# A change to a kernel

A Trainium2 kernel in Tile. Each change is traced through the code before it is run; then its result is given, and at the end why.

## The inputs

From the reference program:

~~~python
D_MODEL = 1024
BATCH = 1
SEQ = 1024
DEPTH = 1
EPS = 1e-6
NEG_INF = -1e30
Q_BLOCK = 128
MLA_HEADS = 8
MLA_NOPE = 64
MLA_ROPE = 32
MLA_V = 64
MLA_Q_RANK = 384
MLA_KV_RANK = 256
ROPE_THETA = 10000.0
NSA_HEADS = 8
NSA_KV_HEADS = 2
NSA_REP = NSA_HEADS // NSA_KV_HEADS
NSA_DH = 64
L_CMP = 32
D_CMP = 16
CMP_HID = 128
L_SEL = 64
N_SEL = 16
W_WIN = 512
D_MIX = MLA_HEADS * MLA_V + NSA_HEADS * NSA_DH
NSA_KV = NSA_KV_HEADS * NSA_DH
D_IN = MLA_Q_RANK + MLA_KV_RANK + MLA_ROPE + NSA_HEADS * NSA_DH + 6 * NSA_KV + 3 * NSA_HEADS
D_FF = 2816
CONV_W = 3
kernel_name = 'mla_nsa_hybrid_convffn'
_drawn_inputs = setup_inputs
def setup_inputs(seed: int = 0) -> dict:
    key = jax.random.key(seed)
    ks = jax.random.split(key, 20)
    f32 = jnp.float32
    L = DEPTH
    def nrm(k, shape, fan_in):
        return jax.random.normal(k, shape, f32) * (fan_in ** -0.5)
    def gain(k, shape):
        return 1.0 + 0.01 * jax.random.normal(k, shape, f32)
    return {
        'x': jax.random.normal(ks[0], (BATCH, SEQ, D_MODEL), f32),
        'attn_norm': gain(ks[1], (L, D_MODEL)),
        'w_in': nrm(ks[2], (L, D_MODEL, D_IN), D_MODEL),
        'q_norm': gain(ks[3], (L, MLA_Q_RANK)),
        'kv_norm': gain(ks[4], (L, MLA_KV_RANK)),
        'w_uq': nrm(ks[5], (L, MLA_Q_RANK, MLA_HEADS * (MLA_NOPE + MLA_ROPE)), MLA_Q_RANK),
        'w_ukv': nrm(ks[6], (L, MLA_KV_RANK, MLA_HEADS * (MLA_NOPE + MLA_V)), MLA_KV_RANK),
        'cmp_pos_k': 0.1 * jax.random.normal(ks[7], (L, L_CMP, NSA_DH), f32),
        'cmp_pos_v': 0.1 * jax.random.normal(ks[8], (L, L_CMP, NSA_DH), f32),
        'cmp_k_w1': nrm(ks[9], (L, L_CMP, NSA_DH, CMP_HID), L_CMP * NSA_DH),
        'cmp_k_w2': nrm(ks[10], (L, CMP_HID, NSA_DH), CMP_HID),
        'cmp_v_w1': nrm(ks[11], (L, L_CMP, NSA_DH, CMP_HID), L_CMP * NSA_DH),
        'cmp_v_w2': nrm(ks[12], (L, CMP_HID, NSA_DH), CMP_HID),
        'w_o': nrm(ks[13], (L, D_MIX, D_MODEL), D_MIX),
        'ffn_norm': gain(ks[14], (L, D_MODEL)),
        'w_up': nrm(ks[15], (L, D_MODEL, 2 * D_FF), D_MODEL),
        'conv_w': nrm(ks[16], (L, CONV_W, 2 * D_FF), CONV_W),
        'conv_b': 0.01 * jax.random.normal(ks[17], (L, 2 * D_FF), f32),
        'w_down': nrm(ks[18], (L, D_FF, D_MODEL), D_FF),
        'final_norm': gain(ks[19], (D_MODEL,)),
    }
def setup_inputs(seed=0):
    import zlib
    import numpy as np
    out = dict(_drawn_inputs(seed))
    spreads = {}
    factors = {'attn_norm': 8.0,
     'q_norm': 8.0,
     'kv_norm': 8.0,
     'cmp_pos_k': 8.0,
     'ffn_norm': 32.247,
     'conv_b': 32.195,
     'final_norm': 32.258,
     'cmp_pos_v': 8.0}
    for name, (base, spread) in spreads.items():
        noise = np.random.default_rng([zlib.crc32(name.encode()), seed]).standard_normal(out[name].shape)
        drawn = base * np.exp(spread * noise) if base else spread * noise
        out[name] = jnp.asarray(drawn.astype(out[name].dtype))
    for name, factor in factors.items():
        out[name] = (out[name] * factor).astype(out[name].dtype)
    return out
~~~

## The kernel

This version passes the check below. Parts that the changes do not touch are left out, as marked.

~~~python
from contextlib import ExitStack
import numpy as np
import concourse.bass as bass
import concourse.tile as tile
from concourse import mybir
from concourse._compat import with_exitstack
F32 = mybir.dt.float32
F32R = mybir.dt.float32r
AF = mybir.ActivationFunctionType
OP = mybir.AluOpType
AX = mybir.AxisListType.X
PSUM = bass.MemoryType.PSUM
DRAM = bass.MemoryType.DRAM
P = 128
T = 1024
DM = 1024
NQ = T // P
KD = DM // P
RANK_Q, RANK_KV = 384, 256
NF = 2816 // P
# ... lines 21 to 26 left out
C_AN, C_QN, C_KVN, C_FN, C_ON = 0, 8, 11, 13, 21
C_CW, C_CB = 29, 29 + 3 * 2 * NF
C_PK = C_CB + 2 * NF
C_PV = C_PK + 32
C_QS = C_PV + 32
C_SL = C_QS + 4
NPRM = C_SL + 8
NS = 37
NW = 3
# ... lines 36 to 41 stand in the diff
    nc = tc.nc
    sb = ctx.enter_context(tc.tile_pool(name="sb", bufs=1))
    ps = ctx.enter_context(tc.tile_pool(name="ps", bufs=1, space=PSUM))
    dr = ctx.enter_context(tc.tile_pool(name="dr", bufs=1, space=DRAM))
    uid = [0]
    def nm(s):
        uid[0] += 1
        return f"{s}{uid[0]}"
    def big(shape, dt=F32, name="s"):
        return sb.tile(shape, dt, name=nm(name), tag="s", bufs=NS)
    def half(shape, dt=F32, name="h"):
        return sb.tile(shape, dt, name=nm(name), tag="h", bufs=NH)
    def const(shape, dt=F32, name="c"):
        return sb.tile(shape, dt, name=name, bufs=1)
    def wide(shape, dt=F32, name="wt"):
# ... lines 57 to 67 left out
    load = nc.sync.dma_start
    move = nc.sync.dma_start
# ... lines 70 to 77 left out
    def split(x, he="act", le="pool", new=big):
        hi, lo = new(list(x.shape), F32R, "hi"), new(list(x.shape), F32R, "lo")
        if he == "act":
            act(hi, x, AF.Copy)
        else:
            dve.tensor_copy(hi, x)
        sub(le, lo, x, hi)
        return hi, lo
    def split_g(x, g):
        hi, lo = big(list(x.shape), F32R, "hi"), big(list(x.shape), F32R, "lo")
        act(hi, x, AF.Copy, scale=g)
        dve.scalar_tensor_tensor(lo, x, g, f(hi), op0=OP.mult, op1=OP.subtract)
        return hi, lo
    prm = const([P, NPRM], name="prm")
    nc.scalar.dma_start(prm[:, :C_CW], io["prm"][:, :C_CW])
# ... lines 93 to 96 left out
    def col(c, n=1):
        return prm[:, c:c + n]
    def load_w(ap, shape):
        w = sb.tile(shape, F32, name=nm("w"), tag="w", bufs=NW)
        with tc.issue_after(turn[load]):
            load(w, ap)
        return w
# ... lines 104 to 106 left out
    def later(n, fn):
        pend.append((clock[0] + n, fn))
    def tick():
        clock[0] += 1
        run_now = [x for x in pend if x[0] <= clock[0]]
        pend[:] = [x for x in pend if x[0] > clock[0]]
        for _, fn in run_now:
            fn()
    def flush():
        while pend:
            tick()
    turn = {}
    def sumsq(acc, x, first, e=None):
        if first:
            act(acc, x, AF.Square)
            return
        s = big(list(x.shape), name="sq")
        act(s, x, AF.Square)
        (e or pool).tensor_tensor(out=acc, in0=s, in1=acc, op=OP.add)
    def rms_cols(accs, n):
        cs = []
        count = accs[0].shape[-1] // P
        for c in range(0, count, 4):
            w = min(4, count - c)
            b = psB()
            for k in range(w):
                for i, acc in enumerate(accs):
                    step = mm(b[:, k:k + 1], acc[:, (c + k) * P:(c + k + 1) * P], ones[:, 0:1],
                              start=i == 0, stop=i == len(accs) - 1)
                    turn["rms"] = step.ins
            v, t = [small([P, 4], n_, 2)[:, :w] for n_ in ("rmv", "rmt")]
            r = small([P, 4], "rmr", 10)[:, :w]
# ... lines 139 to 148 stand in the diff
        for c in range(0, len(cs), 4):
            w = min(4, len(cs) - c)
            b = psB()
# ... lines 152 to 157 stand in the diff
        for c in range(n):
            mm(outs[c], wh, hs[c], start=start, stop=False)
            mm(outs[c], wh, ls[c], start=False, stop=False)
        for c in range(n):
            mm(outs[c], wl, hs[c], start=False, stop=stop)
    def evac_scaled(outs, scale, rs, name="z"):
        t = big([P, T], name=name)
        for c in range(2):
            dve.scalar_tensor_tensor(t[:, c * 512:(c + 1) * 512], outs[c], scale, rs[:, c * 512:(c + 1) * 512],
                                     op0=OP.mult, op1=OP.mult)
        return t
    def distance(shape, pattern, base, name, new):
        d = new(shape, name=name)
        pool.iota(d, pattern=pattern, base=base, channel_multiplier=1, allow_small_or_imprecise_dtypes=True)
        return d
    def mask_into(d, op, lim):
        m = big(list(d.shape), name="m")
        pool.tensor_scalar(m, d, lim, BIG, op0=op, op1=OP.mult)
        pool.tensor_tensor(out=d, in0=d, in1=m, op=OP.add)
    M_KC, M_VC, M_KS, M_KW, M_QN, M_CQ, M_CKV = 0, 1, 2, 3, 4, 8, 11
    xh, xl = [], []
    sq = big([P, T], name="ssq")
    rs_x = big([P, T], name="rsx")
    first_w = [{} for _ in range(3)]
    warm = psB()
    act(sq[:, 0:1], ones[:, 0:1], AF.Copy)
# ... lines 184 to 191 left out
    def first_weights(m, k0, n, new, new_parts, e, dma):
        t, w = new([P, n, P], name="w0"), new_parts([P, 2, n, P], F32R, "w0p")
        in_turn(dma, t, io["w_in"][m][:, k0:k0 + n])
        def parts():
            act(w[:, 0], t, AF.Copy)
# ... lines 197 to 200 left out
    def x_tile(k, s):
        n = s.stop - s.start
        x = big([P, n], name="x")
        in_turn(load, x, io["xT"][k * P:(k + 1) * P, s])
        def parts():
            h, l = split_g(x, col(C_AN + k))
            for c in range(0, n, 512):
                xh[k].append(h[:, c:c + 512])
                xl[k].append(l[:, c:c + 512])
# ... lines 210 to 212 left out
    for k in range(KD):
        xh.append([])
        xl.append([])
    parts, squares = [], []
    for k in range(KD):
# ... lines 218 to 261 left out
    qn_d = dr.tile([P, 4, T], F32, name="qnd")
    move(ksw_d[0], ks_t)
    class Dense:
        def __init__(self, ap, done, mw=P):
            self.ap, self.done, self.mw = ap, done, mw
        def prep(self):
            self.w = split(load_w(self.ap, [P, KD, self.mw]), new=wide)
        def run(self):
            wh, wl = self.w
            a = psA()
            o = [a[:self.mw, 0], a[:self.mw, 1]]
            for k in range(KD):
                mm3(o, wh[:, k], wl[:, k], xh[k], xl[k], k == 0, k == KD - 1)
                tick()
            self.done(o)
# ... lines 277 to 287 left out
    def compress(src, pos0, w1n, w2n, put, t0):
        st = {}
# ... lines 290 to 304 left out
        def first():
            b = psB()
            for j in range(16):
                mm(b[:, :126], st["w1"][j // 8][:, j % 8], st["bt"][j // 8][:, j % 8].rearrange("p g n -> p (g n)"),
                   start=j == 0, stop=j == 15)
            st["hid"] = hid = half([P, 2, 63], name="hid")
            act(hid.rearrange("p g n -> p (g n)"), b[:, :126], AF.Gelu_apprx_tanh)
# ... lines 312 to 332 left out
    k_d = dr.tile([8, 2, 64, T], F32, name="kd")
# ... lines 334 to 342 left out
    def split_rows(t, n, le="dve", new=wide):
# ... lines 344 to 389 left out
    class Values:
        def prep(self):
            self.w = [split(load_w(io["w_v"][:, 4 * j:4 * j + 4], [P, 4, 256])) for j in range(2)]
        def run(self):
            for i in range(NQ):
                b = psB()
                c, s = i // 4, slice(i % 4 * P, (i % 4 + 1) * P)
                for k in range(KD):
                    vh, vl = self.w[k // 4][0][:, k % 4], self.w[k // 4][1][:, k % 4]
                    mm(b[:, :256], xh[k][c][:, s], vh, start=k == 0, stop=False)
                    mm(b[:, :256], xh[k][c][:, s], vl, start=False, stop=False)
                    mm(b[:, :256], xl[k][c][:, s], vh, start=False, stop=k == KD - 1)
                act(vsw[i // 4][:, i % 4], b[:, :256], AF.Copy, scale=rc_x[i])
                tick()
                tick()
# ... lines 405 to 412 left out
    items += latent("kv", M_CKV, 2, RANK_KV, C_KVN)
    for j, fn in enumerate(weights("q", io["w_uq"], 3, 768)):
# ... lines 415 to 422 left out
    def mask_sel():
        dist["sel"] = d_sel = distance([P, T], [[-1, T]], T - P, "dsel", big)
# ... lines 425 to 429 left out
    def proj(n, m, scale):
        w, L = wts[n], lat[n]
        a = psA()
        o = [a[:, 0], a[:, 1]]
        xs = L["parts"]
        for k in range(len(xs)):
            mm3(o, w[k][0][:, m * P:(m + 1) * P], w[k][1][:, m * P:(m + 1) * P], halves(xs[k][0]), halves(xs[k][1]),
                k == 0, k == len(xs) - 1)
            tick()
        return evac_scaled(o, scale, L["rs"], name="pr")
    vm = [big([P, 2, 512], name="v") for _ in range(4)]
    def mla_value(i):
        b = psB()
        s = slice(i * P, (i + 1) * P)
        ckv = lat["kv"]["parts"]
        for k in range(2):
            wh, wl = wts["kv"][k]
            mm(b, ckv[k][0][:, s], wh[:, 512:1024], start=k == 0, stop=False)
            mm(b, ckv[k][0][:, s], wl[:, 512:1024], start=False, stop=False)
            mm(b, ckv[k][1][:, s], wh[:, 512:1024], start=False, stop=k == 1)
        act(vm[i // 2][:, i % 2], b, AF.Copy, scale=lat["kv"]["rc"][i])
        tick()
    def put_rows(t, dst, m, le, new=wide):
        for j, t in enumerate(split_rows(t, P, le, new)):
            move(dst[2 * m:2 * m + 2, j, 0:64, :], f(t))
    def put_rope(t, m):
        for j, t in enumerate(split_rows(t, P)):
            move(q_d[4 * m:4 * m + 4, j, 64:96, :], f(t))
    for j, fn in enumerate(weights("kv", io["w_ukv"], 2, 1024)):
        later(4 + 3 * j, fn)
    for m in range(4):
        t = proj("q", m, -MLA_SCALE)
        later(1, lambda t=t, m=m: put_rows(t, q_d, m, "pool" if m % 2 else "dve"))
    for m in range(2):
        t = proj("q", 4 + m, -MLA_SCALE)
        later(2, lambda t=t: rotate(t, P))
        later(9, lambda t=t, m=m: put_rope(t, m))
    kd = {}
    def dup(j, g):
        t = sb.tile([P, T], F32, name=nm("kw"), tag="w", bufs=NW)
        for q in range(2):
            load(t[64 * q:64 * q + 64], ksw_d[j][64 * g:64 * g + 64])
        kd[j, g] = split(t)
# ... lines 473 to 484 stand in the diff
        if used["act"] + ca <= used["dve"] + cd:
            act(o, b, AF.Copy)
            used["act"] += ca
        else:
            dve.tensor_copy(o, b)
            used["dve"] += cd
    class Unit:
        def __init__(self, rows, value, sink):
            self.rows, self.value, self.sink = rows, value, sink
            self.pt = {}
            self.nb = [r["n"] // P for r in rows]
        def products(self, y):
            r = self.rows[y]
# ... lines 498 to 502 left out
            for j, (lh, rh) in enumerate(passes):
                for s in range(seg):
                    mm(a[:, s, :w], lh, rh[:, s * w:(s + 1) * w], start=j == 0, stop=j == len(passes) - 1)
        def soften(self, y):
            r = self.rows[y]
            n, seg = r["n"], r["seg"]
            r["p"] = p = big([P, n], name="p")
            low = small([P, 1], "low", 8)
            dve.tensor_tensor_reduce(out=p.rearrange("p (a b) -> p a b", a=seg), in0=r["a"][:, :seg, :n // seg],
                                     in1=r["d"].rearrange("p (a b) -> p a b", a=seg), scale=r["scale"], scalar=TOP,
                                     op0=OP.add, op1=OP.min, accum_out=low)
            act(p, p, AF.Exp, bias=low, scale=-1.0, accum_out=r["total"])
            used["dve"] += 0.1 + n * 1.04e-3
            used["act"] += 0.3 + n * 0.83e-3
        def turn(self, y, q):
# ... lines 518 to 522 left out
            for k in range(n):
                nc.tensor.transpose(b[:, k * P:(k + 1) * P], self.rows[y]["p"][:, (4 * q + k) * P:(4 * q + k + 1) * P],
                                    ident)
            if (x, q) not in self.pt:
                self.pt[x, q] = big([P, 4, 2, P], name="pt")
# ... lines 528 to 542 left out
    def attend(groups):
        rows, pre, at = [], {}, {}
        for group in groups:
# ... lines 546 to 551 left out
            for u, extra in group:
                first = len(rows) + order.index((u, 0))
                final = len(rows) + order.index((u, 3))
                for d, fn in extra:
                    if d == "end":
                        at.setdefault(final + LAG + PARTS + 1, []).append(fn)
                    else:
                        (pre if d <= 0 else at).setdefault(max(0, first + d), []).append(fn)
            rows += order
        end = len(rows)
        n = 0
        while n < end + LAG + PARTS + 1 or any(k >= n for k in at):
            t = rows[n - LAG] if 0 <= n - LAG < end else None
            for fn in pre.pop(n, []):
                fn()
            if n < end:
                u, y = rows[n]
# ... lines 569 to 573 left out
            if t:
                t[0].turn(t[1], 1)
                if t[1] == 3:
                    for part in range(PARTS):
                        at.setdefault(n + 1 + part, []).insert(
                            0, lambda v=t[0], part=part: v.values(part, PARTS))
            for fn in at.pop(n, []):
                fn()
            n += 1
    spill_n = dr.tile([P, 4, T], F32, name="spill_n")
    neg_slope = col(C_SL, 8)
    plan = []
# ... lines 586 to 595 stand in the diff
                act(qs[a, g], qn[a], AF.Copy)
                dve.tensor_tensor(out=qs[b, g], in0=qn[a], in1=f(qs)[a, g], op=OP.subtract)
        def cmp_scores():
            b = psB()
            for r in range(4):
                mm(b[:, r * P:(r + 1) * P], st["qn"][:, r], kcb, start=True, stop=True)
            st["s"] = s = half([P, 8, 64], name="sc")
            dve.tensor_tensor(out=s, in0=b.rearrange("p (h n) -> p h n", h=8),
                              in1=dist["cmp"][:, i:i + 1, :].to_broadcast([P, 8, 64]), op=OP.add)
            low = small([P, 8], "lowc", 3)
            dve.tensor_reduce(out=low, in_=s, op=OP.min, axis=AX)
            pool.tensor_tensor(out=s, in0=s, in1=low[:, :, None].to_broadcast([P, 8, 64]), op=OP.subtract)
            pool.tensor_tensor(out=s, in0=s, in1=neg_slope[:, :, None].to_broadcast([P, 8, 64]), op=OP.mult)
        def cmp_exp():
            s = st["s"]
            act(s, s, AF.Exp)
            dve.tensor_reduce(out=st["tot"][:, 0:8].rearrange("p (g r) -> p r g", g=2),
                              in_=s.rearrange("p (r g) n -> p r g n", r=4), op=OP.add, axis=AX)
        def cmp_turn():
# ... lines 615 to 618 left out
            st["tc"] = t = half([P, 512], name="tc")
# ... lines 620 to 624 left out
        def finish():
# ... lines 626 to 628 left out
            dve.tensor_tensor(out=r, in0=b[:24, :P], in1=e1[0:24, q], op=OP.mult)
# ... lines 630 to 634 left out
            for br in range(3):
                rb = half([P, 4, P], name="rb")
# ... lines 637 to 640 left out
                pool.tensor_tensor(out=o, in0=o, in1=rb, op=OP.mult)
                if br:
                    pool.tensor_tensor(out=o, in0=o, in1=st["raw"][br - 1], op=OP.add)
            side(spill_n[:, :, q], st["raw"][2])
        def unit(br, rp):
# ... lines 646 to 648 left out
            rows = []
            for g in range(2):
                for r in (2 * rp, 2 * rp + 1):
# ... lines 652 to 654 left out
                    rows.append(dict(passes=passes, n=n, d=d[:, d.shape[1] - n:], scale=SLOPES[h], total=None, h=h))
# ... lines 656 to 658 left out
            def sink(o):
                copy_out(st["raw"][br][:, 2 * rp:2 * rp + 2, :].rearrange("p r c -> p (r c)"), o, 256)
            u = Unit(rows, value, sink)
            def totals():
                for row in rows:
                    c = 8 * br + row["h"]
                    row["total"] = st["tot"][:, c:c + 1]
# ... lines 666 to 671 stand in the diff
        us[0][1].append((8, cmp_values))
        us[3][1].append(("end", finish))
        return us
    for i in range(2, NQ):
        plan += [[u] for u in nsa_tile(i)]
    thin = nsa_tile(0) + nsa_tile(1)
    spill_m = dr.tile([4, P, T], F32, name="spill_m")
    ms = {}
    def mla_mask():
        ms["d"] = big([P, T], name="dmla")
        pool.iota(ms["d"], pattern=[[-1, T]], base=T - P, channel_multiplier=1, allow_small_or_imprecise_dtypes=True)
        pool.tensor_scalar(ms["d"], ms["d"], 0.0, BIG, op0=OP.is_lt, op1=OP.mult)
    ot = [[None, None] for _ in range(KD)]
    final = {}
    def put_ot(k, c, x):
        ot[k][c] = t = big([P, 2, 512], F32R, "ot")
        act(t[:, 0], x, AF.Copy)
        sub("dve", t[:, 1], x, t[:, 0])
    def fetch_ot(k):
        x = load_w(spill_n[:, k - 4] if k >= 4 else spill_m[k], [P, T])
        for c in range(2):
            put_ot(k, c, halves(x)[c])
    def mla_pair(p):
        st = {}
        def prep():
            st["tot"] = small([P, 2, 2, 4], "totm", 2)
            st["raw"] = big([P, T], name="rawm")
            st["k"] = []
            for a in range(2):
                two = [big([P, T], F32R, "kk") for _ in range(2)]
                for j in range(2):
                    load(f(two[j])[0:64], k_d[2 * p + a, j])
                    load(f(two[j])[64:96], kr_d[j])
                st["k"].append(two)
        def unit(u):
            ut = {}
            rows = []
            def queries():
                ut["q"] = qt = wide([P, 2, 2, 2, P], F32R, "qt")
                for a in range(2):
                    for j in range(2):
                        load(f(qt)[0:96, a, j].rearrange("p a b -> p (a b)"),
                             q_d[2 * p + a, j, :, 2 * u * P:(2 * u + 2) * P])
            def totals():
                for y, row in enumerate(rows):
# ... lines 717 to 719 left out
            for a in range(2):
                for z in range(2):
# ... lines 722 to 725 left out
                    rows.append(dict(passes=passes, n=(2 * u + z + 1) * P, scale=1.0))
# ... lines 727 to 731 left out
            return Unit(rows, value, sink), [(-6, queries), (-1, totals)]
        def finish(c):
            b = psB()
            t = slice(c * 512, (c + 1) * 512)
# ... lines 736 to 739 left out
            if p == 3:
# ... lines 741 to 743 left out
                dve.tensor_tensor(out=raw, in0=raw, in1=b, op=OP.mult)
            else:
                scr = dr.tile([8, P], F32, name=nm("scm"))
                side(scr, r)
                rb = half([P, 512], name="rbm")
# ... lines 749 to 751 left out
                pool.tensor_tensor(out=raw, in0=raw, in1=rb, op=OP.mult)
# ... lines 753 to 756 left out
        us = [unit(u) for u in (3, 2, 1, 0)]
        us[0][1].insert(0, (-9, prep))
        if p == 0:
            us[0][1].insert(0, (-9, mla_mask))
        us[1][1].append(("end", lambda: finish(1)))
        us[3][1].append(("end", lambda: finish(0)))
        if p == 2:
            for j, k in enumerate((4, 5)):
                us[3][1].append((2 * j + 1, lambda k=k: fetch_ot(k)))
        if p == 3:
            for j, k in enumerate((6, 7, 0, 1)):
                us[j // 2][1].append((2 * (j % 2) + 1, lambda k=k: fetch_ot(k)))
            us[2][1].append((1, lambda: final[2, 1]()))
            us[2][1].append((3, lambda: final[2, 0]()))
            us[3][1].append(("end", lambda: final[3, 1]()))
            us[3][1].append(("end", lambda: final[3, 0]()))
        return us
    for j, u in enumerate(mla_pair(0)):
# ... lines 775 to 780 stand in the diff
    def cut(c):
        return slice(c * 512, (c + 1) * 512)
    def acc3(b, wh, wl, h, l, start, stop, skip=False):
        mm(b, wh, h, start=start, stop=False, skip_group_check=skip)
        mm(b, wh, l, start=False, stop=False, skip_group_check=skip)
        mm(b, wl, h, start=False, stop=stop, skip_group_check=skip)
    class Half:
        def __init__(self, c):
            self.c, self.x, self.pairs, self.parts = c, [], [], {}
            self.sq = half([P, 512], name="sq2")
        def fetch(self, j):
            self.pairs.append(big([P, 2, 512], name="x2"))
            load(self.pairs[j], io["xT"][2 * j * P:(2 * j + 2) * P, cut(self.c)].rearrange("(k p) t -> p k t", k=2))
        def put(self, m, b):
            x = self.pairs[m // 2][:, m % 2]
            dve.tensor_tensor(out=x, in0=b, in1=x, op=OP.add)
            nc.scalar.dma_start(x2_d[m][:, cut(self.c)], x)
            if m < KD - 1:
                sumsq(self.sq, x, m == 0)
            else:
                t = half([P, 512], name="sq")
                act(t, x, AF.Square)
                dve.tensor_tensor(out=self.sq, in0=t, in1=self.sq, op=OP.add)
            self.x.append(x)
        def cols(self):
            self.rc = rms_cols([self.sq], DM)
        def rows(self):
            self.rs = half([P, 512], name="rs2")
            rms_rows(self.rs, self.rc)
        def norm(self, m, split_it=True):
            x = self.x[m]
            dve.scalar_tensor_tensor(x, x, col(C_FN + m), self.rs, op0=OP.mult, op1=OP.mult)
            if split_it:
                if m % 2 == 0:
                    self.parts[m // 2] = [big([P, 2, 512], F32R, n) for n in ("nh", "nl")]
                h, l = [t[:, m % 2] for t in self.parts[m // 2]]
                act(h, x, AF.Copy)
# ... lines 818 to 825 stand in the diff
        ws = [wo_w.pop(0) for _ in ms]
        bs = [psB() for _ in ms]
        for ks in (order[:-1], order[-1:]):
            for m, b, (wh, wl) in zip(ms, bs, ws):
                for k in ks:
                    acc3(b, wh[:, k], wl[:, k], ot[k][h.c][:, 0], ot[k][h.c][:, 1],
                         k == order[0], k == order[-1])
                    tick()
        for m, b in zip(ms, bs):
            h.put(m, b)
    hid_d = [dr.tile([P, T], F32, name=nm("hidd")) for _ in range(NF)]
    def conv(m, x, o, n):
        w = [col(C_CW + j * 2 * NF + m) for j in range(3)]
        later(n, lambda: act(o, x, AF.Identity, bias=col(C_CB + m), scale=w[2]))
        later(n + 3, lambda: dve.scalar_tensor_tensor(o[:, 1:], x[:, :T - 1], w[1], o[:, 1:], op0=OP.mult, op1=OP.add))
        later(n + 6, lambda: dve.scalar_tensor_tensor(o[:, 2:], x[:, :T - 2], w[0], o[:, 2:], op0=OP.mult, op1=OP.add))
    def gated(m, xg, xu, gate_first):
        g, u = [big([P, T], name="hc") for _ in range(2)]
        conv(m, xg, g, 4 if gate_first else 7)
        conv(NF + m, xu, u, 8 if gate_first else 3)
        def product():
            act(g, g, AF.Silu)
            h = big([P, T], name="hid")
            pool.tensor_tensor(out=h, in0=g, in1=u, op=OP.mult)
            move(hid_d[m], h)
        later(15, product)
    combined = {}
# ... lines 853 to 859 stand in the diff
        if name[0] == "t":
            h, l = combined[name, k // 2]
        else:
            h, l = (h0, h1)[int(name[2]) - 1].parts[k // 2 + 2 * (int(name[1]) - 1)]
        return h[:, k % 2], l[:, k % 2]
    class Weights:
        def __init__(self, m):
            self.m, self.sums = m, {}
        def fetch(self, tag="w", bufs=NW):
            g, u = [sb.tile([P, KD, P], F32, name=nm("w"), tag=tag, bufs=bufs) for _ in range(2)]
            load(g, io["w_up"][self.m])
            load(u, io["w_up"][NF + self.m])
            self.blocks = dict(a11=g[:, 0:4], a12=g[:, 4:8], a21=u[:, 0:4], a22=u[:, 4:8])
        def get(self, n):
            if n in self.blocks:
                return self.blocks[n]
            a, b, op, e = dict(s1=("a21", "a22", OP.add, dve), s2=("s1", "a11", OP.subtract, pool),
                               s3=("a11", "a21", OP.subtract, dve), s4=("a12", "s2", OP.subtract, pool))[n]
            x, y = self.get(a), self.get(b)
            self.blocks[n] = t = half([P, 4, P], name="ws")
            e.tensor_tensor(out=t, in0=x, in1=y, op=op)
            return t
        def parts(self, j, new):
            x = self.get(("a11", "s2", "a12", "s3", "s1", "a22", "s4")[j])
            t = new([P, 2, 4, P], F32R, "wp")
            act(t[:, 0], x, AF.Copy)
            sub("dve" if j % 2 else "pool", t[:, 1], x, t[:, 0])
            return t
    def block_product(o, w, j, start, stop):
        for k in range(4):
            h, l = tokens(("b11", "t2", "b21", "t3", "t1", "t4", "b22")[j], k)
            acc3(o, w[:, 0, k], w[:, 1, k], h, l, start and k == 0, stop and k == 3, True)
            tick()
    class Pair:
        def __init__(self, m):
            self.m, self.w, self.ops, self.early = m, Weights(m), {}, {}
            self.b = self.c = None
        def fetch_early(self):
            self.we = Weights(self.m)
            self.we.fetch("s", NS)
        def prep_early(self):
            for j in (6, 3):
                self.early[j] = self.we.parts(j, big)
        def run_early(self):
            self.q = big([P, 2, 512], name="q")
            a = psA()
            for i, j in enumerate((6, 3)):
                block_product(a[:, i], self.early[j], j, True, True)
            act(self.q, a, AF.Copy)
        def prep(self, j):
            if j == 0:
                self.w.fetch()
            self.ops[j] = self.w.parts(j, big if j % 2 else wide)
        def run(self, j):
            if j == 0:
                self.a = psA()[:, 0]
                self.out = [big([P, T], name="hg") for _ in range(2)]
            if j == 1:
                self.b = psB()
            if j == 4:
                self.c = psB()
            o = (self.a, self.b, self.a, self.b, self.c, self.b, self.c)[j]
            block_product(o, self.ops.pop(j), j, j in (0, 1, 4), j == 2 or j > 4)
            hg, hu = self.out
            def add(x, y, z=o):
                dve.tensor_tensor(out=x, in0=z, in1=y, op=OP.add)
                return x
            if j == 0:
                self.p1 = half([P, 512], name="p1")
                act(self.p1, o, AF.Copy)
            elif j == 1:
                self.u2 = add(half([P, 512], name="u2"), self.p1)
                if self.early:
                    self.u3 = half([P, 512], name="u3")
                    dve.tensor_tensor(out=self.u3, in0=self.u2, in1=self.q[:, 1], op=OP.add)
                    add(self.q[:, 1], self.p1, self.q[:, 1])
            elif j == 2:
                act(hg[:, :512], o, AF.Copy)
            elif j == 3:
                self.u3 = add(half([P, 512], name="u3"), self.p1)
            elif j == 4:
                add(hu[:, 512:], self.u3)
                if self.early:
                    dve.tensor_tensor(out=self.u2, in0=self.u2, in1=self.q[:, 0], op=OP.add)
                    add(hg[:, 512:], self.u2)
            elif j == 5:
                add(hu[:, :512], self.q[:, 1] if self.early else self.p1)
                if self.early:
                    gated(self.m, hg, hu, True)
            else:
                add(hg[:, 512:], self.u2)
                gated(self.m, hg, hu, False)
    EARLY = 3
    pairs = [Pair(m) for m in range(NF)]
    steps = [(p, j) for p in pairs for j in range(7) if p.m >= EARLY or j not in (6, 3)]
    AHEAD = 6
    F0, F1 = 1, 4
    def prep(n):
        if n < len(steps):
            steps[n][0].prep(steps[n][1])
    KF = NF // 2
    LOADS, PARTS_AHEAD, HELD, SKEW = 4, 2, 3, 2
# ... lines 962 to 966 left out
    down = [("2", k) for k in range(KF)] + side_by_side("6", "5") + side_by_side("1", "7")
    down += [("4", k) for k in range(KF)] + [("3", k) for k in range(KF)]
    live, ops, acc, res = {}, {}, {}, {}
    def fetch_down(i):
        if i >= len(down):
            return
        name, k = down[i]
        top, bottom = [io["w_down"][(j * KF + k) * P:(j * KF + k + 1) * P] for j in range(2)]
        def get(n, ap):
            live[n, k] = t = half([P, 512], name=n)
            load(t, ap)
        if name in "23":
            get("a12", bottom[:, :512])
        if name in "24":
            get("b21", hid_d[KF + k][:, :512])
        if name in "64":
            get("a22", bottom[:, 512:])
        if name in "61":
            live["row", k] = load_w(top, [P, DM])
        if name == "6":
            live["b1", k] = big([P, T], name="b1")
            load(live["b1", k], hid_d[k])
            if k % 2 == 0:
                t = big([P, 2, 512], name="b22")
                live["b22", k], live["b22", k + 1] = t[:, 0], t[:, 1]
            load(live["b22", k], hid_d[KF + k][:, 512:])
    def prep_down(i):
# ... lines 994 to 998 left out
        add, minus = OP.add, OP.subtract
# ... lines 1000 to 1031 left out
        ops[name, k] = wide([P, 2, 512], F32R, "wp"), big([P, 2, 512], F32R, "bp")
# ... lines 1033 to 1037 left out
    def banks(name):
        if name in "614":
            return [psB() for _ in range(3)] + [ps.tile([P, 512], F32, name=nm("O"), tag="O", bufs=1)]
        a = [psA(), psA()]
        return [a[m // 2][:, m % 2] for m in range(4)]
    def block_tiles(name):
        res[name] = [big([P, 2, 512], name=name) for _ in range(2)]
    def at(name, m):
        return res[name][m // 2][:, m % 2]
# ... lines 1047 to 1053 left out
    class Out:
# ... lines 1055 to 1057 left out
        def add(self, x):
            if self.first:
                act(self.sq, x, AF.Square)
            else:
                t = half([P, 512], name="sq")
                act(t, x, AF.Square)
                sum_into(pool, self.sq, t, self.sq)
            self.first = False
    outs = {}
    def before(name):
        if name == "2":
            block_tiles("c11")
            for j in range(2):
                x2_into(res["c11"][j], 2 * j, 0)
        elif name == "4":
            block_tiles("c21")
            for j in range(2):
                x2_into(res["c21"][j], 4 + 2 * j, 0)
    def after(name):
        b = acc.pop(name)
        if name == "2":
            for m in range(4):
                sum_into(dve, at("c11", m), b[m], at("c11", m))
        elif name in "65":
            block_tiles("p" + name)
            for m in range(4):
                act(at("p" + name, m), b[m], AF.Copy)
        elif name == "1":
            block_tiles("p1")
            for m in range(4):
                act(at("p1", m), b[m], AF.Copy)
                sum_into(dve, at("p6", m), b[m], at("p6", m))
            block_tiles("c12")
            for j in range(2):
                sum_into(dve, res["c12"][j], res["p6"][j], res["p5"][j])
                later(2 + 4 * j, lambda j=j: sum_into(dve, res["c11"][j], res["c11"][j], res["p1"][j]))
        elif name == "7":
            for m in range(4):
                sum_into(dve, at("p6", m), b[m], at("p6", m))
            for j in range(2):
                later(2 + 4 * j, lambda j=j: sum_into(dve, res["c21"][j], res["c21"][j], res["p6"][j]))
                later(4 + 4 * j, lambda j=j: sum_into(dve, res["p5"][j], res["p5"][j], res["p6"][j]))
                later(16 + 4 * j, lambda j=j: plus_x2("p5", j, 4 + 2 * j, 1))
                later(48 + 4 * j, lambda j=j: plus_x2("c12", j, 2 * j, 1))
            outs[0] = Out()
            for m in range(4):
                later(30 + 2 * m, lambda m=m: outs[0].add(at("c11", m)))
        elif name == "4":
            for m in range(4):
                sum_into(dve, at("c21", m), b[m], at("c21", m))
            for m in range(4):
                later(2 + 2 * m, lambda m=m: outs[0].add(at("c21", m)))
            later(14, lambda: res.update(rc=rms_cols([outs[0].sq], DM)))
            def rows():
                res["rs"] = big([P, 512], name="rs3")
                rms_rows(res["rs"], res["rc"])
            later(20, rows)
            for m in range(KD):
                later(20 + 2 * m, lambda m=m: finish("c11" if m < 4 else "c21", m % 4, m, slice(0, 512), res["rs"], 0))
# ... lines 1117 to 1134 stand in the diff
        for t in range(2):
            s = slice(t * 256, (t + 1) * 256)
            for m in (0, 2, 1, 3):
                w = slice(m * P, (m + 1) * P)
                for i, (a, x) in enumerate(held):
                    acc3(b[m][:, s], a[:, 0, w], a[:, 1, w], x[:, 0, s], x[:, 1, s], False, i == HELD - 1, True)
                y = at("c12", m)[:, s]
                sum_into(dve, y, b[m][:, s], y)
                q = half([P, 256], name="sq")
                act(q, y, AF.Square)
                if m < 3:
                    sum_into(dve, outs[1].sq[:, s], q, outs[1].sq[:, s])
# ... lines 1147 to 1165 stand in the diff
    later(6, h1.cols)
    later(12, h1.rows)
    for m in range(KD):
        later(14 + m, lambda m=m: h1.norm(m, m >= 4))
    for j in range(2):
        later(24 + 2 * j, lambda j=j: combine("t3", j))
    h0.fetch(0)
    for m in range(KD):
        if m < KD - 1:
            wo_prep(KD + m + 1)
        if 0 <= m - F0 < EARLY:
            pairs[m - F0].fetch_early()
# ... lines 1178 to 1194 stand in the diff
            for i in range(LOADS):
                fetch_down(i)
        p.run(j)
    for i in range(PARTS_AHEAD):
        prep_down(i)
    for i, (name, k) in enumerate(down):
        fetch_down(i + LOADS)
        prep_down(i + PARTS_AHEAD)
        if i >= len(down) - HELD:
            continue
        if k == 0:
            before(name)
            acc[name] = banks(name)
        a, b = ops.pop((name, k))
        for m in range(4):
            w = slice(m * P, (m + 1) * P)
            acc3(acc[name][m], a[:, 0, w], a[:, 1, w], b[:, 0], b[:, 1], k == 0, k == KF - 1, name == "3")
            tick()
        if k == KF - 1:
            after(name)
    flush()
    tail()
def layout(inputs):
    a = {k: np.asarray(v) for k, v in inputs.items()}
    f4 = np.float32
    def cols(v):
        return np.asarray(v, f4).reshape(-1, P).T
    d = {}
    d["xT"] = a["x"][0].T
    w = a["w_in"][0]
    offs = np.cumsum([0, 384, 256, 32, 512] + [128] * 6 + [24])
    cq, ckv, kr, qn, kc, vc, ks, vs, kw, vw, gt = [np.arange(offs[i], offs[i + 1]) for i in range(11)]
    tiles = [kc, vc, ks, kw]
    tiles += [np.concatenate([qn[64 * r:64 * r + 64], qn[64 * (4 + r):64 * (4 + r) + 64]]) for r in range(4)]
# ... lines 1229 to 1246 left out
    wo = a["w_o"][0]
    nsa = wo[512:].reshape(8, 64, DM)
    wo = np.concatenate([wo[:512]] + [nsa[[r, 4 + r]].reshape(P, DM) for r in range(4)])
    d["w_o"] = np.stack([ktiles(wo[:, P * m:P * m + P]) for m in range(KD)])
# ... lines 1251 to 1253 left out
    for c, n in ((C_AN, "attn_norm"), (C_QN, "q_norm"), (C_KVN, "kv_norm"), (C_FN, "ffn_norm"), (C_CB, "conv_b")):
        v = cols(a[n][0])
        prm[:, c:c + v.shape[1]] = v
    prm[:, C_ON:C_ON + KD] = cols(a["final_norm"])
    prm[:, C_CW:C_CB] = cols(a["conv_w"][0])
# ... lines 1259 to 1276 left out
def kernel(**inputs):
# ... lines 1278 to 1281 left out
    io = {n: nc.dram_tensor(f"in_{n}", a.shape, F32, kind="ExternalInput").ap() for n, a in arrays.items()}
# ... lines 1283 to 1287 left out
~~~

## The check

Each version is built for the chip and then run in the instruction-level simulator with its race detector on. The run must end, and the outputs must be finite and agree with the reference within bounds. A version can fail by a data race, a semaphore race, a deadlock, NaN or inf, wrong values, a read of memory that it has not written, or a refusal by the build. The simulator fills memory that was never written with NaN and refuses most reads of bytes that still belong to an earlier tile. Tile gives a tile its slot at its first write; tiles of one tag take their slots in the order in which the code first writes them, while other ready work may be reordered; a deadlock over slots is found when the kernel is built. The race detector takes semaphore waits and drains, with what follows from them, as order. Queue order serves between TensorE's matmuls and transposes, except in the row-tile case below; on another engine it does not order a compute instruction's write after an earlier compute instruction's read, whatever the distance. It also counts as data races, when nothing orders them, two engines on one PSUM bank and 32-partition quadrant, reads included; two matmuls from different row tiles of one tiling mode into one bank and quadrant; and two Pool instructions in which different Q7 cores both read or both write the same 16 partitions, the cores being counted from each operand's start partition. A wait on an engine's compute instruction covers its earlier compute instructions. Most reads of SBUF or PSUM bytes last written under another tensor's name are refused, padding included.

## Change 1, to the kernel above

~~~diff
--- before.py
+++ after.py
@@ -36,6 +36,7 @@
 NT = 4
 NH = 10
 WARM = 8
+FIRST = 1
 RC, RR = (6, 0), (6, 2)
 @with_exitstack
 def body(ctx: ExitStack, tc: tile.TileContext, io, out):
@@ -139,10 +140,9 @@
             dve.tensor_scalar(v, b[:, :w], 1.0 / n, EPS, op0=OP.mult, op1=OP.add)
             act(t, v, AF.Sqrt)
             dve.reciprocal(r, t)
-            dve.tensor_tensor(out=t, in0=r, in1=r, op=OP.mult)
+            dve.scalar_tensor_tensor(t, r, -0.5, r, op0=OP.mult, op1=OP.mult)
             dve.tensor_tensor(out=t, in0=t, in1=v, op=OP.mult)
-            dve.tensor_scalar(t, t, -0.5, 1.5, op0=OP.mult, op1=OP.add)
-            dve.tensor_tensor(out=r, in0=r, in1=t, op=OP.mult)
+            dve.scalar_tensor_tensor(r, t, 1.5, r, op0=OP.add, op1=OP.mult)
             cs += [r[:, k:k + 1] for k in range(w)]
         return cs
     def rms_rows(rs, cs):
@@ -152,6 +152,8 @@
             for k in range(w):
                 step = mm(b[:, k * P:(k + 1) * P], cs[c + k].to_broadcast([P, P]), ident, start=True, stop=True)
                 turn["rms"] = step.ins
+            if rs is None:
+                return b[:, :w * P]
             dve.tensor_copy(rs[:, c * P:(c + w) * P], b[:, :w * P])
     def mm3(outs, wh, wl, hs, ls, start, stop):
         n = len(outs)
@@ -473,12 +475,6 @@
     for j in range(2):
         for g in range(2):
             later(1 + 3 * g + 10 * j, lambda j=j, g=g: dup(j, g))
-    for m in range(4):
-        t = proj("kv", m, 1.0)
-        later(1, lambda t=t, m=m: put_rows(t, k_d, m, "dve", big))
-        mla_value(2 * m)
-        mla_value(2 * m + 1)
-    flush()
     used = {"act": 0.0, "dve": 0.0}
     def copy_out(o, b, n):
         ca, cd = 0.06 + n * 0.83e-3, 0.08 + n * 1.04e-3
@@ -586,10 +582,15 @@
     def nsa_tile(i):
         q = slice(i * P, (i + 1) * P)
         st = {}
+        def fetch():
+            st["qn"] = half([P, 4, P], name="qn")
+            load(st["qn"], qn_d[:, :, q])
         def prep():
             st["tot"] = small([P, 24], "tot", 3)
             st["raw"] = [half([P, 4, P], name="raw") for _ in range(3)]
-            st["qn"] = qn = load_w(qn_d[:, :, q], [P, 4, P])
+            if "qn" not in st:
+                st["qn"] = load_w(qn_d[:, :, q], [P, 4, P])
+            qn = st["qn"]
             st["qs"] = qs = wide([P, 2, 4, P], F32R, "qs")
             for g in range(2):
                 a, b = slice(64 * g, 64 * g + 64), slice(64 - 64 * g, 128 - 64 * g)
@@ -666,6 +667,8 @@
             return u, [(-1, totals)]
         us = [unit(1, 0), unit(1, 1), unit(2, 0), unit(2, 1)]
         us[0][1].insert(0, (-8, prep))
+        if i == 2:
+            us[0][1].insert(0, (-8, fetch))
         us[0][1].append((1, cmp_scores))
         us[0][1].append((4, cmp_exp))
         us[0][1].append((6, cmp_turn))
@@ -775,6 +778,16 @@
         plan.append([u] + thin[2 * j:2 * j + 2])
     for p in range(1, 4):
         plan += [[u] for u in mla_pair(p)]
+    plan[0][0][1].pop(0)[1]()
+    first = plan[0][0][1].pop(0)[1]
+    for m in range(4):
+        t = proj("kv", m, 1.0)
+        later(1, lambda t=t, m=m: put_rows(t, k_d, m, "dve", big))
+        if m == FIRST:
+            first()
+        mla_value(2 * m)
+        mla_value(2 * m + 1)
+    flush()
     attend(plan)
     x2_d = dr.tile([KD, P, T], F32, name="x2d")
     order = [4, 5, 6, 7, 0, 1, 2, 3]
@@ -818,8 +831,8 @@
                 sub("dve" if m % 2 else "pool", l, x, h)
     h0, h1 = Half(0), Half(1)
     wo_w = []
-    def wo_prep(m):
-        wo_w.append(split(load_w(io["w_o"][m % KD], [P, KD, P]), le="dve" if m % 2 or m >= KD else "pool", new=wide))
+    def wo_prep(m, new=wide):
+        wo_w.append(split(load_w(io["w_o"][m % KD], [P, KD, P]), le="dve" if m % 2 or m >= KD else "pool", new=new))
     def wo_tiles(h, ms):
         if ms[-1] % 2 and ms[-1] < KD - 1:
             h.fetch(ms[-1] // 2 + 1)
@@ -853,7 +866,7 @@
     def combine(name, j):
         x0, x1 = h0.pairs, h1.pairs
         o, a, b = {"t3": lambda: (x1[2 + j], x1[2 + j], x1[j]), "t1": lambda: (x1[j], x1[j], x0[j]),
-                   "t2": lambda: (x0[j], x0[j], x1[2 + j]), "t4": lambda: (x0[2 + j], x0[2 + j], x0[j])}[name]()
+                   "t2": lambda: (x1[2 + j], x1[2 + j], x0[j]), "t4": lambda: (x0[2 + j], x0[2 + j], x1[2 + j])}[name]()
         dve.tensor_tensor(out=o, in0=a, in1=b, op=OP.add if name == "t2" else OP.subtract)
         combined[name, j] = split(o, le="pool" if j else "dve")
     def tokens(name, k):
@@ -1117,18 +1130,19 @@
             outs[1] = Out()
             for m in range(4):
                 later(12 + 2 * m, lambda m=m: outs[1].add(at("p5", m)))
+            for m in (2, 3):
+                later(20 + m, lambda m=m: act(at("p5", m), at("p5", m), AF.Copy, scale=col(C_ON + 4 + m)))
     def finish(name, j, m, s, rs, c):
         x = at(name, j)[:, s]
         dve.scalar_tensor_tensor(x, x, col(C_ON + m), rs, op0=OP.mult, op1=OP.mult)
         if m % 2:
-            move(out[(m - 1) * P:(m + 1) * P, cut(c)][:, s].rearrange("(k p) t -> p k t", k=2), res[name][j // 2][:, :, s])
+            put_out(m - 1, c, s, res[name][j // 2][:, :, s])
+    def put_out(m, c, s, y):
+        move(out[m * P:(m + 2) * P, cut(c)][:, s].rearrange("(k p) t -> p k t", k=2), y)
     def tail():
         held = [ops.pop(("3", k)) for k in range(KF - HELD, KF)]
         b = acc.pop("3")
         rc, rs = {}, {}
-        def rows(t):
-            rs[t] = half([P, 256], name="rst")
-            rms_rows(rs[t], rc[t])
         def cols(t):
             rc[t] = rms_cols([outs[1].sq[:, t * 256:(t + 1) * 256], sq[t]], DM)
         sq = {}
@@ -1147,19 +1161,24 @@
                 sq[t] = q
                 if t == 1 and m == 2:
                     cols(0)
-        rows(0)
+        rs[0] = rms_rows(None, rc[0])
         cols(1)
         for t in range(2):
             s = slice(t * 256, (t + 1) * 256)
             if t:
-                rows(1)
-            for m in range(KD):
+                rs[1] = rms_rows(None, rc[1])
+            r = half([P, 256], name="rst")
+            act(r, rs[t], AF.Copy)
+            y = res["p5"][1][:, :, s]
+            pool.tensor_tensor(out=y, in0=y, in1=r[:, None, :].to_broadcast([P, 2, 256]), op=OP.mult)
+            for m in range(KD - 2):
                 finish("c12" if m < 4 else "p5", m % 4, m, s, rs[t], 1)
+            put_out(KD - 2, 1, s, y)
     h1.fetch(0)
     wo_prep(0)
     wo_prep(1)
+    wo_prep(2, big)
     wo_tiles(h1, [0, 1])
-    wo_prep(2)
     for m in range(2, KD):
         wo_prep(m + 1)
         wo_tiles(h1, [m])
@@ -1178,17 +1197,17 @@
         if 0 <= m - F1 < EARLY:
             pairs[m - F1].prep_early()
         wo_tiles(h0, [m])
+    for n in range(AHEAD):
+        prep(n)
     later(4, h0.cols)
     later(8, h0.rows)
     for m in range(KD):
         later(9 + m, lambda m=m: h0.norm(m))
-    for i, n in enumerate(("t1", "t2", "t4")):
+    for i, n in enumerate(("t2", "t1", "t4")):
         for j in range(2):
             later(18 + 6 * i + 2 * j, lambda n=n, j=j: combine(n, j))
     for m in range(EARLY):
         pairs[m].run_early()
-    for n in range(AHEAD):
-        prep(n)
     for n, (p, j) in enumerate(steps):
         prep(n + AHEAD)
         if n == len(steps) - 4:
~~~

### Trace

1. Hunks in order.
 - `FIRST = 1` is added.
 - `rms_cols`: the Newton step shrinks from four DVE instructions to three on `t` and `r` ([P, w]).
 - `rms_rows`: with `rs is None` it returns the psB bank slice `b[:, :w * P]`.
 - The "kv" projection loop and `flush()` move from before `used` to just before `attend(plan)`.
 - `nsa_tile`: tile 2 gets `fetch`, a tag "h" tile for `qn`. `prep` uses it if present.
 - `plan[0]` loses two entries, run by hand around the kv loop.
 - `wo_prep` gains `new`, and `wo_prep(2, big)` moves ahead of the first `wo_tiles`.
 - `combine`: t2 lands in `x1[2 + j]`, and t4 reads it there. The order becomes t2, t1, t4.
 - After "4": ACT pre-scales `p5` m=2,3 at clocks 22 and 23.
 - `put_out` is factored out, and `tail` uses PSUM rows, one ACT copy and a Pool product.
 - The first six `prep(n)` move before the `h0` laters and `run_early`.

2. Newton arithmetic. Old: `t = r*r*v`, then `1.5 - 0.5t`, then `r*t`. New: `t = (r*-0.5)*r`, `t = t*v`, `r = (t+1.5)*r`, which is the same 1.5 − 0.5·r²·v times r. All operands are SBUF starting at partition 0, and the scalars are immediates. Tile tracks the in-place `r`. The values agree to rounding.

3. Does `plan[0][0][1].pop(0)` take the right entries? `plan[0]` is `[us[0]]` of tile 2, and its list starts as `[(-1, totals)]`. `insert(0, (-8, prep))` and then `insert(0, (-8, fetch))` give fetch, prep, totals, and so on. The first pop runs fetch and the second saves prep. `first()` runs once at m=1, so `st["tot"]`, `raw` and `qs` exist before `attend`. `totals` stays at -1. That order is correct.

4. Does plan construction need something that only the moved `flush()` creates? `unit` runs eagerly and now precedes the kv loop. `st["qs"]` is set only in `prep`, after `unit` even in the old code, so the query part of `passes` had to be looked up late already. `kd[j, g]` is filled by laters 1 to 14, and 18 ticks pass in the six q projections only if those laters were queued earlier; they are queued after them. Whether `passes` touches `kd` eagerly sits in left-out lines 652-654, and the `passes` expansion in 498-502 is hidden too. `d=d[:, d.shape[1] - n:]` is eager and needs `dist["sel"]`. The place where `mask_sel` is called is left out. Nothing printed shows a missing name, but a residue of doubt remains.

5. Who writes `qn_d` before `fetch`? The writes belong to the projection items, whose queueing is left out. After the items, six q projections of three ticks give 18 ticks before the fetch, so a short delay has fired. Tile orders the DRAM read after the writes it has seen. This closes as far as the printed lines reach.

6. Slots for the early prep. `qn` is a 2 KiB tile in tag "h", and its last reader is `cmp_scores` at offset 1, so it leaves before most of the attention's halves arrive. `raw` gets no slot until `copy_out`. `qs` takes one of 4 wide slots at m=1. `put_rope` of the last q projection fires at 9 ticks, in the kv loop's m=2 (four ticks per m: two in `proj`, one in each `mla_value`), and needs two wide tiles. Three remain. The kv `put_rows` uses `big`. None of these needs the slot that `qs` holds, so no cycle forms.

7. `wo_prep(2, big)`. Three `load_w` tiles fit NW=3. Splits 0 and 1 take 4 wide slots and split 2 takes two bigs, against 16 `ot` tiles and two `h1` pairs: about 20 of 37, with attention leftovers released by code already written. `wo_w.pop(0)` still yields 0, 1, 2. This holds.

8. `combine` algebra. t3 left `x1[2+j]` = b22−b12, already split into `combined["t3"]`. New t2 = t3 + `x0[j]` = b22−b12+b11, as before. t1 = `x1[j] - x0[j]`, with `x0[j]` still b11 because t2 no longer overwrites it. t4 = `x0[2+j]` − t2. The products are unchanged. Residuals are written from `put` into `x2_d`, so they do not come from these tiles.

9. Are the combinations ready? Norms run at clocks 9 to 16, t2 at 18 and 20, t1 at 24 and 26, t4 at 30 and 32. `run_early` spends 24 ticks, then j=0 runs 24-28, j=1 (t2) starts at 28, j=2 at 32, j=4 (t1) at 36 and j=5 (t4) at 40. Every dictionary key exists first. t3 was made 24 and 26 ticks into the 64-tick h0 output loop.

10. Does moving the six preps exhaust tag "s" (37)? At the start: `h1.pairs` 4, `h0.pairs` 4, h1 parts 4, t3 4, early operands 6, which is 22. Preps j=1 and j=5 of pair 0 add 2, giving 24. After pair 0 of `run_early`: −2, +1 for `q` = 23. Norms at 9 to 15 add 8 = 31, and after pair 1 it is 30. t2 at 18: 32. At 20 one early operand is gone and 2 are added: 33. At 24: −1 +2 = 34, then `x0[0]` and `x1[0]` go: 32. The third `q` makes 33 and `prep(6)` 34. t1 at 26: 36, then 34. t4 at 30: 36, then 34. At 32: 35, then 33. The peak of 36 in this stretch stays below 37.

11. Other tags for those preps. Wide: pair 0 j=0, 2, 4 and pair 1 j=0 make exactly NT=4. The `wo` wides are all consumed by earlier matmuls, and nothing between takes a wide. `prep(7)` (wide) comes after `run(0)` frees one. "w": pair 1 needs four over three slots, but pair 0's `g` is last read at j=2, before. Halves are only s1 and s2. No deadlock.

12. Pre-scaling `p5`. `outs[1].add` reads m=2,3 at 16 and 18, and the scales come at 22 and 23, so squares see unscaled values. "3" runs 8×4=32 ticks before `flush`, and `plus_x2("p5", …)` at 16 and 20 after "7" is over before "4" (44 ticks) ends. Columns `C_ON + 4 + m` are 6 and 7, matching rows 6 and 7. `c12` was summed from `p5` earlier. Values hold.

13. Tail in PSUM. `rc[t]` has 2 columns, so `rms_rows(None, …)` returns after one pass with all 256 columns. Each `start=True` matmul is a single write, so clearing bits in the bank loses nothing, by the Trainium skill's PSUM page. `finish` gives DVE one PSUM input, which is legal. Pool reads only `y` and `r`, both SBUF; GpSimd cannot touch PSUM, and the ACT copy into `r` respects that. Could ACT and DVE read one bank at once? Tile serializes same-bank pairs of two engines within a tensor. `banks` shows three psB tiles live together, enough for rows 0, cols 1 and rows 1.

14. Output coverage. `finish` does m=0..5 with stores at 1, 3 and 5; `put_out(KD - 2, 1, s, y)` stores rows 6 and 7 for both halves of the second 512 tokens. `y` is `res["p5"][1]`, scaled by column and then by row. Every row is written once.

15. Weighing. No fault follows from a printed line. The riskiest new access is DVE and ACT reading the psB bank in the tail, closed by Tile's bank ordering and the three psB slots. The count in tag "s" reaches 36 of 37 in the stretch traced in step 10, and the wide tiles of the six preps fill NT=4 exactly. The remaining doubt is the eager lookups in `unit` and the hidden queueing of the `qn_d` writes. The forecast is a pass.

Verdict before the run: it passes the check (chance of passing: 84 in 100).

### Result

The version passed the check.

## Why change 1 passed

A near version produced NaN or inf:

~~~text
output 0 (1, 1024, 1024): relative error nan (under 2e-2 is asked for); farthest at (0, 0, 0): nan for 43.22639465332031; 1048576 of 1048576 elements are not finite
~~~

From that version to this one:

~~~diff
--- before.py
+++ after.py
@@ -1175,4 +1175,63 @@
                 finish("c12" if m < 4 else "p5", m % 4, m, s, rs[t], 1)
             put_out(KD - 2, 1, s, y)
+    h1.fetch(0)
+    wo_prep(0)
+    wo_prep(1)
+    wo_prep(2, big)
+    wo_tiles(h1, [0, 1])
+    for m in range(2, KD):
+        wo_prep(m + 1)
+        wo_tiles(h1, [m])
+    later(6, h1.cols)
+    later(12, h1.rows)
+    for m in range(KD):
+        later(14 + m, lambda m=m: h1.norm(m, m >= 4))
+    for j in range(2):
+        later(24 + 2 * j, lambda j=j: combine("t3", j))
+    h0.fetch(0)
+    for m in range(KD):
+        if m < KD - 1:
+            wo_prep(KD + m + 1)
+        if 0 <= m - F0 < EARLY:
+            pairs[m - F0].fetch_early()
+        if 0 <= m - F1 < EARLY:
+            pairs[m - F1].prep_early()
+        wo_tiles(h0, [m])
+    for n in range(AHEAD):
+        prep(n)
+    later(4, h0.cols)
+    later(8, h0.rows)
+    for m in range(KD):
+        later(9 + m, lambda m=m: h0.norm(m))
+    for i, n in enumerate(("t2", "t1", "t4")):
+        for j in range(2):
+            later(18 + 6 * i + 2 * j, lambda n=n, j=j: combine(n, j))
+    for m in range(EARLY):
+        pairs[m].run_early()
+    for n, (p, j) in enumerate(steps):
+        prep(n + AHEAD)
+        if n == len(steps) - 4:
+            for i in range(LOADS):
+                fetch_down(i)
+        p.run(j)
+    for i in range(PARTS_AHEAD):
+        prep_down(i)
+    for i, (name, k) in enumerate(down):
+        fetch_down(i + LOADS)
+        prep_down(i + PARTS_AHEAD)
+        if i >= len(down) - HELD:
+            continue
+        if k == 0:
+            before(name)
+            acc[name] = banks(name)
+        a, b = ops.pop((name, k))
+        for m in range(4):
+            w = slice(m * P, (m + 1) * P)
+            acc3(acc[name][m], a[:, 0, w], a[:, 1, w], b[:, 0], b[:, 1], k == 0, k == KF - 1, name == "3")
+            tick()
+        if k == KF - 1:
+            after(name)
+    flush()
+    tail()
 def layout(inputs):
     a = {k: np.asarray(v) for k, v in inputs.items()}
~~~

The widest break is output never stored. DRAM `out` gets data only through `move(out[...])` in `put_out`, reached from `finish` and, for the last two row blocks, from `put_out(KD - 2, 1, s, y)` in `tail`. In the passing version the driver runs `p.run(j)`, then the `down` loop with `after(name)`. That queues the `finish` calls for the first 512 tokens; the 32 ticks of "3" run those for m=0 to 6, `flush()` runs the last one, and `tail()` stores the other 512.

The near version ends `body` right after defining `tail`, so the output projection, the FFN and the stores are never issued. Its message fits: 1048576 of 1048576 elements not finite is 1024 × 1024, all of `out`, with the first at (0, 0, 0). The rule comes from the statement of the check: memory never written holds NaN.

Within the change itself, the riskiest rewiring is `combine`. `"t2": lambda: (x1[2 + j], x1[2 + j], x0[j])` keeps `x0[j]` intact for t1, and the order, now t2, t1, t4, still runs t2 before t4, which reads t2 from `x1[2 + j]`. In `tail`, Pool reads only SBUF `y` and `r`; ACT copies the PSUM row first, as the Trainium skill's PSUM page requires of GpSimd. Variants that break these lines: not run.

On a chip. No chip run of this version is shown, and a pass in the simulator leaves that open.

The trace in hindsight. The forecast was right. Steps 8 and 14 decided it: step 8 keeps t1, t2, t3 and t4 at their old values, and step 14 covers the second 512 tokens once. The driver calls that make the stores happen were used but not examined as a risk. Recounts agree: 24 ticks in `run_early`, 64 in the h0 output loop, 4 wide tiles in the first six preps, 32 ticks for "3". Steps 4, 5 and 6 rested partly on left-out lines; the pass settles the doubts about names looked up in `unit`, about `qn_d`, and about slots.

To carry over. When a change moves or edits a kernel's driver section, confirm that every queued closure is flushed and that each slice of the output is reached by a store that is really called, the last `tail()` included.
